# A change to a kernel

A Trainium2 kernel in raw Bass. Each change is traced through the code before it is run; then its result is given, and at the end why.

## The inputs

From the reference program:

~~~python
D_MODEL = 2048
BATCH = 1
SEQ = 256
DEPTH = 1
N_MIXERS = 4
GROUP_WIDTH = D_MODEL // N_MIXERS
N_HEADS_GLA = 4
N_HEADS_GDN = 4
N_POOL_GROUPS = 4
N_HEADS_FOX = 4
HEAD_DIM = GROUP_WIDTH // 4
GLA_KEY_DIM = HEAD_DIM // 2
GLA_GATE_RANK = 16
GLA_GATE_TAU = 16.0
GDN_CONV = 4
POOL_WINDOWS = (2, 4, 8, 16)
POOL_GROUP_DIM = GROUP_WIDTH // N_POOL_GROUPS
CHUNK = 64
FOX_BLOCK = 128
D_FF = 256 * int(math.ceil(8 * D_MODEL / 3 / 256))
FFN_CONV = 3
EPS = 1e-6
IN_SPLITS = (
    N_HEADS_GLA * GLA_KEY_DIM,
    N_HEADS_GLA * GLA_KEY_DIM,
    GROUP_WIDTH,
    GROUP_WIDTH,
    GLA_GATE_RANK,
    3 * GROUP_WIDTH,
    GROUP_WIDTH,
    N_HEADS_GDN,
    N_HEADS_GDN,
    GROUP_WIDTH,
    GROUP_WIDTH,
    GROUP_WIDTH,
    GROUP_WIDTH,
    N_HEADS_FOX,
)
IN_WIDTH = sum(IN_SPLITS)
SPLIT_IDX = tuple(sum(IN_SPLITS[:i + 1]) for i in range(len(IN_SPLITS) - 1))
HEAD_DIM_2 = 64
NSA_HEADS = 16
NSA_KV_HEADS = 2
NSA_HPG = NSA_HEADS // NSA_KV_HEADS
NEG = -1e30
def setup_inputs(seed=0):
    out = dict(first_inputs(seed))
    for name, value in second_inputs(seed + 1).items():
        if name != "x":
            out[name + "_2"] = value
    return out
def setup_inputs(seed=0):
    import zlib
    import numpy as np
    out = dict(_drawn_inputs(seed))
    spreads = {}
    factors = {'gla_w_lr': 3.4,
     'gla_b_lr': 8.0,
     'gla_norm': 4.491,
     'gdn_a_log': 6.163,
     'gdn_norm': 5.134,
     'pool_scale': 3.726,
     'fox_f_bias': 116.848,
     'ffn_conv_b': 8.0,
     'attn_norm_2': 7.218,
     'cmp_pos_k_2': 8.0,
     'sinks_2': 38.136,
     'ffn_norm_2': 41.7,
     'final_norm_2': 22.082,
     'cmp_pos_v_2': 8.0}
    for name, (base, spread) in spreads.items():
        noise = np.random.default_rng([zlib.crc32(name.encode()), seed]).standard_normal(out[name].shape)
        drawn = base * np.exp(spread * noise) if base else spread * noise
        out[name] = jnp.asarray(drawn.astype(out[name].dtype))
    for name, factor in factors.items():
        out[name] = (out[name] * factor).astype(out[name].dtype)
    return out
~~~

## The kernel

This version passes the check below. Parts that the changes do not touch are left out, as marked.

~~~python
from contextlib import ExitStack
import concourse.bass as bass
import numpy as np
from concourse import mybir
ALU = mybir.AluOpType
ACT = mybir.ActivationFunctionType
F32 = mybir.dt.float32
I32 = mybir.dt.int32
U32 = mybir.dt.uint32
X_AXIS = mybir.AxisListType.X
P = 128
T = 256
NT = T // P
D = 2048
KT = D // P
# ... lines 16 to 19 left out
DK = 64
CH = 64
SUB = 16
# ... lines 23 to 91 left out
    at, off = {}, 0
    for name, c in cols.items():
        at[name] = (off, c.shape[1])
        off += c.shape[1]
    return at, np.concatenate([np.asarray(c, np.float32) for c in cols.values()], axis=1)
# ... lines 97 to 116 left out
        self.eng, self.at, self.own, self.n, self.turn = eng, at, own, {}, None
    def __call__(self, ins, name=None, wait=True):
# ... lines 119 to 125 left out
        self.per, self.turn, self.before = per, i, dict(self.n)
# ... lines 127 to 132 left out
def build(nc, a, out, scratch, shifted):
    ctx = ExitStack()
    sb = lambda n, s, d=F32: ctx.enter_context(nc.sbuf_tensor(n, s, d))
    sems = {}
    def sem(name):
        name = STEP_OF[name][0] if name in STEP_OF else name
        if name not in sems:
            sems[name] = ctx.enter_context(nc.semaphore(name))
        return sems[name]
    def at(name, n):
        return sem(name), n + STEP_OF[name][1] if name in STEP_OF else n
# ... lines 144 to 153 left out
    hT = sb("hT", [P, KT, T])
# ... lines 155 to 162 left out
    ps = ctx.enter_context(nc.psum_tensor("ps", [P, 8, NB], F32))
    flat_proj = proj[:].rearrange("p t n -> p (t n)")
    def carve(base, sizes):
        views, off = {}, 0
        for name, shape in sizes.items():
            n = int(np.prod(shape))
            v = base[:, off:off + n]
            if len(shape) == 2:
                v = v.rearrange("p (a b) -> p a b", b=shape[1])
            elif len(shape) == 3:
                v = v.rearrange("p (a b c) -> p a b c", b=shape[1], c=shape[2])
            views[name] = v
            off += n
        assert off <= base.shape[1], (off, base.shape)
        return views
    fox = carve(arena[:], {
        "q": (4, T), "k": (4, T), "z": (1, 8), "e": (1, 8), "l": (1, 8), "cum": (1, 8), "decay": (4, 384), "logit": (4, 384),
        "max": (1, 8), "sum": (1, 8), "rec": (1, 8), "pT": (4, 384)})
    pool = carve(hT[:].rearrange("p k t -> p (k t)"), {"u": (4, T + 16), "w": (4, T + 16), "w2": (4, T + 16), "pw": (4, P), "w_lr": (1, T)})
# ... lines 182 to 185 left out
    mod = carve(arena[:], {"ring": (4, 2, MB), "acc": (4, MB)})
    mod |= carve(arena[:, 4608:], {"late": (4, 2, MB)})
    MOD_UNITS = KT // 2
    MOD_EARLY = 10 * MOD_UNITS
    flat_hT = hT[:].rearrange("p k t -> p (k t)")
    pair_buf = lambda n: (gla["pair"][:, 0], flat_hT[:, 0:1024], gla["pair"][:, 1], flat_hT[:, 1024:2048])[n]
    pair_view = lambda n: pair_buf(n).rearrange("p (s b t) -> p s b t", s=8, b=T // SUB)
    key_blocks = lambda t, i: proj[:, t, POOL_U + 512 * i:POOL_U + 512 * (i + 1)].rearrange("p (c m) -> p c m", c=4)
    far_scratch = proj[:, :, POOL_U + 1536:POOL_U + 1920]
    far_k = lambda i: far_scratch[:, :, 32 * i * (i - 1):32 * i * (i + 1)].rearrange("p g (c s) -> p g c s", c=4)
    far_q = proj[:, :, GLA_Q:GLA_Q + 192].rearrange("p g (c b t) -> p g c b t", c=4, b=SUBS - 1)
    gate_pairs = gates[:].rearrange("p g (q b n) -> p (g q) b n", b=2, n=NB)
    w_lr = pool["w_lr"][0:16, 0, :]
    gla = carve(arena[:], {
        "q": (2, T), "k": (2, T), "gate": (4, T), "lr": (1, T), "z": (2, T), "e": (2, T), "b": (2, T), "pair": (2, 2048),
        "v": (4, 512), "att": (2, T), "qe": (2, T), "ke": (2, T), "ke_tok": (8, P), "state": (2, P)})
    TURNS = [(FOX_Q, P, 2, "act"), (FOX_Q + 256, P, 2, "act"), (FOX_K, P, 2, "vec"), (FOX_K + 256, P, 2, "vec"),
             (POOL_U, P, 2, "vec"), (POOL_U + 256, P, 2, "vec"),
             (GLA_Q, P, 2, "act"), (GLA_K, P, 2, "vec"), (GLA_G, P, 2, "act"), (GLA_G + 256, P, 2, "act"), (GLA_LR, 16, 1, "vec")]
    TURNS += [(GDN_QKV + 256 * j, P, 2, "vec") for j in range(6)] + [(GDN_G, P, 2, "act"), (GDN_G + 256, P, 2, "act")]
    FOX_T, POOL_T, GLA_T, GDN_T = 0, 4, 6, 11
    def turn_taken(g):
        who = TURNS[g][3]
        return sem("turn_" + who), sum(t[3] == who for t in TURNS[:g + 1])
    gdn = carve(arena[:], {
        "in": (12, 260), "conv": (12, T), "gate": (4, T), "sq": (8, T), "beta": (1, 8), "z": (1, 8), "e": (1, 8), "l": (1, 8), "u1": (1, 8),
        "g": (1, 8), "cum": (1, 8), "ecum": (1, 8), "fac": (2, 8), "decay": (1, 4), "state": (4, P), "new": (4, P), "u": (8, P)})
    part_y = arena[:, 11776:12800].rearrange("p (t n) -> p t n", t=NT)
    gdn |= carve(flat_proj, {"rows": (8, P), "erows": (8, P), "dT": (8, P), "LT": (8, P), "off": (8, P), "inv": (8, P), "invT": (8, P),
                             "X": (8, P), "attnT": (8, P), "wT": (8, P), "kb": (4, T)})
    gdn |= carve(hT[:].rearrange("p k t -> p (k t)"), {"k_end": (2, 8, P), "k_w": (8, P), "v_b": (8, P)})
    ffn = carve(arena[:], {"y": (1, NB), "y2": (2, NB), "gate": (4, T), "act": (2, 4, T)})
    p2 = flat_proj[:, 0:NT * W2].rearrange("p (t n) -> p t n", t=NT)
    DOWN = FF // P // SLOTS
    BRANCHES = ("slc", "win", "cmp", "ban")
    UNITS = [(t, br) for t in range(NT) for br in BRANCHES]
    NU = len(UNITS)
# ... lines 223 to 229 stand in the diff
        "w2": (2, P), "gate": (6, 16), "least": (NU, 2), "sum": (NU, 2), "sink": (NU, 2), "esink": (NU, 2)})
    kv_twice = yT[:].rearrange("p k t -> p (k t)")[:, 0:20 * P].rearrange("p (s m) -> p s m", m=P)
    TWICE = (KC, VC, KSL, KW, KB)
    rel = sb("rel", [32, 32])
    bias_rows = arena[0:32, 4 * 3 * MB:4 * 3 * MB + 384]
    KCOL = (KSL, KW, KB)
    VCOL = (VSL, VW, VB)
    HEADS, TOP = 8, 16
    PICKS = HEADS * TOP
    SIDES = 2 * HEADS
    peer = carve(arena[:], {"q": (2, 2, T), "score": (HEADS, 2, P), "sum": (1, TOP * TOP), "hot": (TOP, TOP), "val": (2, TOP), "at_f": (2, TOP),
                            "hi_f": (1, TOP), "lo_f": (1, TOP), "e1": (1, TOP), "e2": (1, TOP)})
    later = gates[:, 0, :].rearrange("p (c n) -> p c n", n=P)
    spare = flat_proj[:, 4 * D:]
    peer |= carve(spare, {"best": (2 * HEADS, TOP), "h": (1, 2 * PICKS), "weight": (1, 2 * PICKS), "keys": (2, P), "keysT": (2, P), "h16": (1, 16), "total": (1, 2 * HEADS),
                          "at_u": (2, TOP), "pick_u": (1, TOP), "part_u": (1, TOP), "expert": (1, 2 * PICKS)})
    GS = NT * HEADS
    EARLY = 4
    U_ROW = lambda g, r: r if g == 0 else TOP * (2 * g - 1) + 2 * r
    V_ROW = lambda g, r: TOP * (2 * g + 1) + (r if g == GS - 1 else 2 * r + 1)
    def by_pe(g):
        return tuple(range(0, TOP, 2)) if g == GS - 1 else tuple(r for r in range(TOP) if r % 4 != 3)
    DIAGS = [sum(len(by_pe(i)) for i in range(g)) for g in range(GS + 1)]
    v_added = lambda g: row_free(V_ROW(g, by_pe(g)[-1]))
    diag = gates[:, 1, 0:12 * P].rearrange("p (s m) -> p s m", m=P)
    out_gain = hT[:].rearrange("p k t -> p (k t)")[:, 0:D]
    row_slots = [flat_proj[:, D * s:D * (s + 1)] for s in range(4)] + [arena[:, 4608 + D * s:4608 + D * (s + 1)] for s in range(4)]
    ROWS = len(row_slots)
    row_in = lambda n: at(f"row{n % ROWS}", 16 * (n // ROWS + 1))
# ... lines 259 to 263 left out
    def _(sp):
        def load(name, dst, src):
            sp.dma_start(dst, src).then_inc(sem(name), 16)
# ... lines 267 to 283 left out
        def stream(view, blk, n, tail, col0=0):
            with sp.Fori(0, n) as i:
                for s in range(SLOTS):
                    slot_load(view, blk * SLOTS, s, False, bass.ds(i * NB + col0, NB), NB, i * SLOTS)
            if tail:
                for s in range(SLOTS):
                    slot_load(view, (blk + n) * SLOTS, s, False, slice(n * NB + col0, n * NB + col0 + tail), tail)
# ... lines 291 to 294 left out
        def in2_loads(first, end):
            for b in range(first, end):
                w = min(NB, W2 - NB * b)
                for q in range(SLOTS):
                    slot_load(w1v["w_in_2"], (BLK["in2"] + b) * SLOTS, q, False, slice(NB * b, NB * b + w), w)
# ... lines 300 to 332 left out
        with sp.Fori(0, 11) as i:
# ... lines 334 to 337 left out
        with sp.Fori(0, DOWN) as i:
# ... lines 339 to 343 left out
        for m, name in enumerate(("cmp_w1_k_2", "cmp_w1_v_2")):
            load("cmp_w_in", hyb["w1"][:, m], a[name].rearrange("(j p) n -> p j n", p=P))
        for m, name in enumerate(("cmp_w2_k_2", "cmp_w2_v_2")):
            for c in range(2):
                load("cmp_w_in", hst["w2"][:, m, DK * c:DK * (c + 1)], a[name])
        sp.wait_ge(*at("bias_saved", 32))
        load("bias_in", hyb["bias"], bass.AP(shifted.tensor, P - 1, [[383, P], [P * 384, 32], [1, T]]))
# ... lines 351 to 357 left out
        for t in range(NT):
            for half in range(2):
                cols = slice(D // 2 * half, D // 2 * (half + 1))
# ... lines 361 to 364 left out
    def _(pool_eng):
        def mod_load(cols, j):
            pool_eng.dma_start(mod["ring"][:, j % 4], w_mod[:, 2 * j:2 * j + 2, cols]).then_inc(sem(f"mod_slot{j % 4}"), 16)
        for j in range(4):
            mod_load(slice(0, MB), j)
        pool_eng.memset(gates[:], 0.0).then_inc(sem("gates_zero"), 1)
        for j in range(4, MOD_UNITS):
            pool_eng.wait_ge(*at("mod_used", j - 3))
            mod_load(slice(0, MB), j)
        with pool_eng.Fori(1, 10) as i:
# ... lines 375 to 392 left out
        for g, win in enumerate(WINS):
            src = (pw, pw2)[g % 2]
            plink(pool_eng.tensor_tensor(src[:, g, 16:32], src[:, g, 16:32], inv[:, g, :], ALU.mult))
            plink(pool_eng.tensor_scalar(src[:, g, 32:N], src[:, g, 32:N], 1.0 / win, None, ALU.mult))
# ... lines 397 to 405 left out
        def q_in(i, past):
            for k, col in enumerate((QA, QB)):
                ins = pool_eng.tensor_copy(hyb["q_in"][:, k], p2[:, :, bass.ds(i * P + (col + P * past), P)])
            ins.then_inc(sem("q_in"), 1)
        def scaled(i, past, u):
            t, br = UNITS[u]
            n = {"cmp": (7, 15)[t]}.get(br, P * (t + 1))
            pool_eng.wait_ge(*at("att_fac", at_unit(i, past, u + 1)))
            p = hyb["p"][:, u % 4, :, 0:n]
            pool_eng.tensor_tensor(p, p, hst["sum"][:, u, :].unsqueeze(2).to_broadcast([P, 2, n]), ALU.mult).then_inc(sem("att_p"), 1)
        def head_pair(i, past, more=True):
            for u in range(NU):
                scaled(i, past, u)
                if u == 0 and more:
                    pool_eng.wait_ge(*(at("att_turned", at_unit(i, past, -3)) if past else at("q_turned", 1)))
                    q_in(i, past + 1)
        pool_eng.wait_ge(*at("kv_twice", 1))
        q_in(0, 0)
        head_pair(0, 0)
        with pool_eng.Fori(0, 6) as i:
            head_pair(i, 1)
        head_pair(0, 7, False)
# ... lines 428 to 442 left out
    def _(act):
        link = Chain(act, at, "act_chain")
# ... lines 445 to 447 left out
        def norm(n, scaled=True):
# ... lines 449 to 456 left out
            act.activation(xs[:, 1], x[:, 1], ACT.Copy, scale=stat[:, 7:8]).then_inc(sem("xs_act"), 1)
        def norm_cols(n, scale, shift):
            for g in range(0, 8, 2):
                act.wait_ge(*at("hT_turned", n * 8 + g + 1))
                for k in range(2):
                    f = 2 * g + k
                    ins = act.activation(hT[:, f, :], ps[:, g % 4, T * k:T * (k + 1)], ACT.Identity, scale=scale[:, f:f + 1],
                                         bias=shift[:, f:f + 1] if shift is not None else 0.0)
                ins.then_inc(sem("hT_act"), 1)
        def raw_cols(n, g, bank, scale):
            act.wait_ge(*at("hT_turned", 16 + 4 * (n - 2) + g + 1))
            for k in range(KS):
                f = KS * g + k
                ins = act.activation(hT[:, f, :], ps[:, bank + k // 2, T * (k % 2):T * (k % 2 + 1)], ACT.Copy, scale=scale[:, f:f + 1])
            ins.then_inc(sem("hT_act"), 1)
        def evac(blk, n, dst, tail, tiles=1, col0=0, scale=None):
            def one(turn, cols, b, w):
                act.wait_ge(*at("unit_used", turn + SLOTS * (blk + b + 1)))
                pair = 2 * (b % 2)
                if scale is None:
                    ins = act.copy(dst[:, 0:tiles, cols], ps[:, pair:pair + tiles, 0:w])
                else:
                    ins = act.activation(dst[:, 0, cols], ps[:, pair, 0:w], ACT.Copy, scale=scale)
                ins.then_inc(sem("evac_act"), 1)
            with act.Fori(0, n // 2) as i:
                for b in range(2):
                    one(i * (2 * SLOTS), bass.ds(i * (2 * NB) + b * NB + col0, NB), b, NB)
            if n % 2:
                one(0, slice((n - 1) * NB + col0, n * NB + col0), n - 1, NB)
            if tail:
                one(0, slice(n * NB + col0, n * NB + col0 + tail), n, tail)
# ... lines 488 to 493 left out
        for g in range(8):
            act.wait_ge(*at("hT_turned", g + 1))
            act.copy(hT[:, 2 * g:2 * g + 2, :], ps[:, g % 4, :].rearrange("p (k t) -> p k t", k=2)).then_inc(sem("hT_raw"), 1)
        for q in range(SLOTS):
            act.wait_ge(*at("mod_cols", q + 1))
            for f in range(KS * q, KS * q + 2):
                ins = act.activation(hT[:, f, :], hT[:, f, :], ACT.Identity, scale=mod_col[:, 16 + f:17 + f], bias=mod_col[:, f:f + 1])
# ... lines 501 to 509 left out
        def log1p_exp(n, e, out):
            act.wait_ge(*at("abs_z", n + 1))
            link(act.activation(e, e, ACT.Exp, scale=-1.0), "exp_z")
            link(act.activation(out, e, ACT.Ln, bias=1.0), "ln_z")
        act.wait_ge(*at("mod_used", MOD_EARLY))
        for j in range(2):
            act_turn(act.activation(fox["q"][:, 2 * j:2 * j + 2, :], taken(FOX_T + j).rearrange("p (h t) -> p h t", h=2), ACT.Copy, scale=HD ** -0.5))
# ... lines 517 to 527 left out
        for g in range(4):
            act.wait_ge(*at("pool_y", 1))
            act.activation(yT[:, 8 + g, :], ps[:, 5 + g // 2, T * (g % 2):T * (g % 2 + 1)], ACT.Copy, scale=vc("pool_scale", g))\
# ... lines 531 to 533 left out
        act_turn(act.activation(gla["q"], taken(GLA_T).rearrange("p (h t) -> p h t", h=2), ACT.Copy, scale=DK ** -0.5))
# ... lines 535 to 551 left out
        def head_norm(m, sq):
# ... lines 553 to 556 left out
            link(act.activation(sq, ps[:, 4:6, :].rearrange("p a b -> p (a b)"), ACT.Ln, bias=stat[:, 30:31], scale=1.0 / HD), "o_ln")
            act.activation(sq, sq, ACT.Exp, scale=-0.5).then_inc(sem("o_root"), 1)
        head_norm(0, gla["pair"].rearrange("p a b -> p (a b)")[:, 0:1024])
# ... lines 560 to 569 left out
        for i in range(12):
            ins = act.activation(gdn["conv"][:, i, :], gdn["in"][:, i, 1:T + 1], ACT.Copy, scale=vc("gdn_conv", i))
# ... lines 572 to 580 left out
        act.activation(gdn["sq"], gdn["sq"], ACT.Exp, scale=-0.5).then_inc(sem("qk_root"), 1)
# ... lines 582 to 587 left out
        for c2 in range(2):
            r = slice(CH * c2, CH * (c2 + 1))
# ... lines 590 to 593 left out
        for n in range(8):
            src = ps[:, n // 4, P * (n % 4):P * (n % 4 + 1)]
            for c2 in range(2):
                act.activation(gdn["k_end"][:, c2, n, :], src, ACT.Copy, scale=gdn["fac"][:, c2, n:n + 1])
            ins = act.activation(gdn["k_w"][:, n, :], src, ACT.Copy, scale=gsm("u1")[:, n:n + 1])
# ... lines 599 to 625 left out
        def conv_group(i):
            act.wait_ge(*at("unit_used", i * 8 + SLOTS * (BLK["up"] + 1)))
            act.wait_ge(*at("up_free", i + 1))
            for f in range(4):
                act.activation(ffn["gate"][:, f, :], ps[:, f, 0:T], ACT.Identity, scale=vcols[:, 2, bass.ds(i * 4 + f, 1)],
# ... lines 631 to 633 left out
        with act.Fori(0, 10) as i:
# ... lines 635 to 641 left out
            act.copy(ffn["act"][:, j], act_store[:, 4 * j:4 * j + 4, :]).then_inc(sem("staged"), 1)
        with act.Fori(2, DOWN - 1, 2) as i:
            for par in range(2):
                act.wait_ge(*at("unit_used", i * SLOTS + SLOTS * (BLK["down"] - 1 + par)))
                act.copy(ffn["act"][:, par], act_store[:, bass.ds(i * 4 + 4 * par, 4), :]).then_inc(sem("staged"), 1)
        act.wait_ge(*at("unit_used", SLOTS * (BLK["down"] + DOWN - 2)))
        act.copy(ffn["act"][:, 0], act_store[:, 4 * (DOWN - 1):4 * DOWN, :]).then_inc(sem("staged"), 1)
        for g in range(4):
            raw_cols(2, g, 2 * g, vc("attn_norm", 0, 16))
        act.wait_ge(*at("x_done", 5))
        norm(2, scaled=False)
        act.wait_ge(*at("x_done", 6))
        norm(3, scaled=False)
        act.wait_ge(*at("xs_vec", 3))
        evac(BLK["in2"], 6, p2, W2 - 6 * NB, scale=stat[:, 8:9])
        act.wait_ge(*at("evac_vec", EVB["out2"] + 2))
        act.wait_ge(*at("evac_act", EVB["out2"] + 2))
        for t in range(NT):
            act.activation(hst["gate"][:, 3 * t:3 * t + 3, :], p2[:, t, GATE:GATE + 48].rearrange("p (h b) -> p b h", b=3), ACT.Sigmoid)\
               .then_inc(sem("gate_sig"), 1)
        for m in range(2):
            act.wait_ge(*at("cmp_hid", m + 1))
            act.activation(hyb["hid"][:, m, :], ps[:, 2 + m, 0:30], ACT.Gelu_apprx_tanh).then_inc(sem("cmp_gelu"), 1)
        def softmax_exp(i, past, u):
            t, br = UNITS[u % NU]
            n = {"cmp": (7, 15)[t]}.get(br, P * (t + 1))
            act.wait_ge(*at("att_max", at_unit(i, past, u + 1)))
            if br == "ban":
                act.activation(hst["esink"][:, u % NU, :], hst["sink"][:, u % NU, :], ACT.Exp)
            for h in range(2):
                ins = act.activation(hyb["p"][:, u % 4, h, 0:n], ps[:, u % 4, T * h:T * h + n], ACT.Exp, bias=hst["least"][:, u % NU, h:h + 1], scale=-1.0,
# ... lines 673 to 682 stand in the diff
            if more and u in (2, 3):
                q_out(u - 2)
            if past or u >= 2:
# ... lines 686 to 692 stand in the diff
        for u in range(2):
            softmax_exp(0, 0, u)
        def attended(i, past, k, u):
            act.wait_ge(*at("att_pv", at_unit(i, past, u + 2)))
            act.copy(yT[:, bass.ds(i + (past + 8 * k), 1), :], ps[:, 6 + k, 0:T].unsqueeze(1)).then_inc(sem("att_out"), 1)
        def head_pair(i, past, more=True):
            for u in range(NU):
                if u + 2 < NU or more:
                    softmax_exp(i, past, u + 2)
                turned_out(i, past, u, more)
                if u < 2 and past:
                    attended(i, past - 1, u, NU - 2 + u)
        head_pair(0, 0)
        with act.Fori(0, 6) as i:
            head_pair(i, 1)
        head_pair(0, 7, False)
        for k in range(2):
            attended(0, 7, k, NU - 2 + k)
        act.wait_ge(*at("att_out", 17))
        act.dma_start(peer["keys"], a["peer_subkeys_2"].rearrange("s n d -> n s d")).then_inc(sem("keys_in"), 16)
        residual_evac(BLK["out2"], EVB["out2"], lambda i: raw_cols(3, i, 4 + 2 * (i % 2), vc("ffn_norm2", 0, 16)) if i < 3 else None)
        raw_cols(3, 3, 6, vc("ffn_norm2", 0, 16))
        act.wait_ge(*at("x_done", 7))
        norm(4, scaled=False)
        def best_exp(g):
            act.wait_ge(*at("best_shift", g + 1))
            w = peer["weight"][:, 0, TOP * g:TOP * (g + 1)]
            act.activation(w, w, ACT.Exp, accum_out=peer["total"][:, 0, g:g + 1]).then_inc(sem("best_exp"), 1)
        def last_norm(t):
            for half in range(2):
                cols = slice(D // 2 * half, D // 2 * (half + 1))
                act.wait_ge(*at("x_done", 8 + 2 * t + half))
                act.activation(xs[:, t, cols], x[:, t, cols], ACT.Square, accum_out=stat[:, 2 * half + t:2 * half + t + 1]).then_inc(sem("squares"), 1)
            act.wait_ge(*at("mean_sq", 6 + t))
            act.activation(stat[:, 4 + t:5 + t], stat[:, 2 + t:3 + t], ACT.Sqrt, scale=1.0 / D, bias=stat[:, 30:31]).then_inc(sem("root"), 1)
        def take_head(h):
            if h % 2:
                act.wait_ge(*at("unit_used", SLOTS * (BLK["wq"] + h // 2 + 1)))
            else:
                act.wait_ge(*at("wq_even", h // 2 + 1))
            pair = 4 + 2 * (h % 2)
            act.copy(peer["q"][:, h % 2], ps[:, pair:pair + 2, 0:T]).then_inc(sem("wq_out"), 1)
            act.wait_ge(*at("keys_scored", h + 1))
            if h == 0:
                act.wait_ge(*at("xs_scaled", 1))
            scored = ps[:, pair:pair + 2, T:2 * T].rearrange("p t (s n) -> p t s n", s=2)
            act.activation(peer["score"][:, h], scored[:, 0], ACT.Copy, scale=stat[:, 6:7]).then_inc(sem("score_out"), 1)
            act.activation(later[:, 2 * h:2 * h + 2, :], scored[:, 1], ACT.Copy, scale=stat[:, 7:8]).then_inc(sem("later_out"), 1)
# ... lines 741 to 746 left out
        for g in range(GS):
# ... lines 748 to 753 left out
            for j, r in enumerate(by_pe(g)):
                act.activation(diag[:, j, :], ident, ACT.Copy, scale=peer["weight"][:, 0, TOP * g + r:TOP * g + r + 1]).then_inc(sem("diag_out"), 1)
# ... lines 756 to 764 left out
    def _(pe):
# ... lines 766 to 772 left out
        def mod_sums(used, first, n, dst, fresh):
            pe.wait_ge(*at("mod_used", used))
            for j in range(n):
                ins = pe.matmul(dst[:, j:j + 1], flat_acc[:, P * (first + j):P * (first + j + 1)], ones[:, 0:1], start=fresh, stop=True, skip_group_check=True)
# ... lines 777 to 796 left out
        def project(lhs, blk, ev, n, tail, by_vec=True, begin=None):
# ... lines 798 to 815 left out
            if alone < n - n % 2:
                with pe.Fori(alone // 2, n // 2) as i:
# ... lines 818 to 836 left out
        for q in range(SLOTS):
# ... lines 838 to 840 left out
            for b in range(SLOTS):
                pe.wait_ge(sem(f"slot{b}"), 16 * (q + 1))
                for k in range(KS):
                    for t in range(NT):
                        ins = pe.matmul(ps[:, 2 * b + t, 0:FIRST], hT[:, KS * q + k, P * t:P * (t + 1)], ring[:, b, k, 0:FIRST],
                                        start=(q == 0 and k == 0), stop=(q == SLOTS - 1 and k == KS - 1), skip_group_check=True)
                ins.then_inc(sem("unit_used"), 1)
        project(hT, BLK["in1"] + SLOTS, EVB["in1"] + SLOTS, 7, W1 - SLOTS * FIRST - 7 * NB, by_vec=False)
# ... lines 849 to 916 left out
        def out1_unit(u, bank, start=False, stop=False):
# ... lines 918 to 942 left out
        for n in range(4):
            g, half = n // 2, n % 2
            d = pair_view(n)
            dst = ps[:, 4 + g, 0:T].rearrange("p (b t) -> p b t", t=SUB)[:, :, 8 * half:SUB]
            pe.wait_ge(*at("pair_q", n + 1))
            for s in range(8):
                key = 8 * half + s
                ins = pe.matmul(dst, tb("spread")[:, SUB - 1 - key:SUB - 1 - key + P], d[:, s], start=(key == 0), stop=(key == SUB - 1), skip_group_check=True)
# ... lines 951 to 954 left out
        for c in range(4):
            for h in range(4):
                g, r = h // 2, slice(CH * (h % 2), CH * (h % 2) + CH)
                dst = ps[:, 6 + h % 2, T * g + CH * c:T * g + CH * (c + 1)]
                ins = pe.matmul(dst, gla["v"][r, c, P * h:P * (h + 1)], gla["att"][r, g, CH * c:CH * (c + 1)],
                                start=True, stop=(c == 0), skip_group_check=True)
                if c > 0:
                    if h == 0:
                        pe.wait_ge(*at("gla_state", c))
                    ins = pe.matmul(dst, gla["state"][r, g, :], gla["qe"][r, g, CH * c:CH * (c + 1)],
# ... lines 965 to 976 left out
        head_norm(0, gla["pair"].rearrange("p a b -> p (a b)")[:, 0:1024])
# ... lines 978 to 980 left out
        tok = lambda n: slice(P * (n // 4), P * (n // 4 + 1))
# ... lines 982 to 1051 left out
        for n in range(8):
            dst = slice(P * (n % 4), P * (n % 4 + 1))
            pe.matmul(ps[:, 4 + n // 4, dst], gdn["invT"][:, n, :], gdn["v_b"][:, n, :], start=True, stop=True)
            ins = pe.matmul(ps[:, 6 + n // 4, dst], gdn["k_w"][:, n, :], gdn["invT"][:, n, :], start=True, stop=True)
# ... lines 1056 to 1059 left out
        for c in range(4):
# ... lines 1061 to 1072 left out
            for h in range(4):
                dst = ps[:, 6 + h % 2, T * (h // 2) + CH * c:T * (h // 2) + CH * (c + 1)]
                ins = pe.matmul(dst, new[:, h, :], gdn["attnT"][:, 4 * t + h, CH * c2:CH * (c2 + 1)], start=True, stop=(c == 0), skip_group_check=True)
                if c > 0:
                    ins = pe.matmul(dst, gdn["state"][:, h, :], gdn["conv"][:, h, CH * c:CH * (c + 1)], start=False, stop=True, skip_group_check=True)
# ... lines 1078 to 1090 left out
        def up_group(i, last=False):
            for m, free in enumerate(("gate_free", "up_free")):
                pe.wait_ge(sem(free), i + 1)
                for s in range(SLOTS):
# ... lines 1095 to 1097 left out
                    for k in range(KS):
                        for f in range(4):
                            ins = pe.matmul(ps[:, 4 * m + f, 0:T], ring[:, s, k, P * f:P * (f + 1)], hT[:, KS * s + k, :],
# ... lines 1101 to 1109 left out
        with pe.Fori(0, 10) as i:
# ... lines 1111 to 1124 left out
        with pe.Fori(1, DOWN - 2, 2) as i:
            down_group(i, 0, 1, False, False)
            down_group(i, 1, 0, False, False)
        down_group(0, DOWN - 2, 1, False, False)
        down_group(0, DOWN - 1, 0, False, True)
        def in2_cols(b, q):
            if b == 0:
                for g in ((0, 1), (2, 3), (), ())[q]:
                    pe.wait_ge(*at("x_done", 2 + g))
                    raw_turn(2, g, 2 * g)
                pe.wait_ge(*at("hT_act", 8 + q + 1))
        project(hT, BLK["in2"], EVB["in2"], 6, W2 - 6 * NB, begin=(2, in2_cols))
        pe.wait_ge(*at("evac_act", EVB["out2"] + 2))
        pe.wait_ge(*at("evac_vec", EVB["out2"] + 2))
        pe.wait_ge(*at("kv_twice", 1))
        for i, bank in enumerate((0, 1, 4, 5, 6)):
            for g in range(2):
                for t in range(NT):
                    ins = pe.transpose(ps[:, bank, T * g + P * t:T * g + P * (t + 1)], kv_twice[:, 4 * i + 2 * t + g, :], ident)
            ins.then_inc(sem("kv_turned"), 1)
        pe.wait_ge(*at("cmp_w_in", 16 * 6))
        for m in range(2):
            pe.wait_ge(*at("xk", 4 * m + 4))
            for j in range(16):
                half, c = j // 8, 8 * (j // 8) + j % 8
                ins = pe.matmul(ps[:, 2 + m, 0:30], hyb["w1"][:, m, j, :], hyb["xk"][:, 4 * half + 2 * m:4 * half + 2 * m + 2, c:c + 113:8], start=(j == 0), stop=(j == 15))
            ins.then_inc(sem("cmp_hid"), 1)
        pe.wait_ge(*at("cmp_gelu", 2))
        pe.matmul(ps[:, 0, 0:30], hst["w2"][:, 0, :], hyb["hid"][:, 0, :], start=True, stop=True)
        for g in range(2):
# ... lines 1155 to 1177 stand in the diff
            return ins
        def turn_p(i, past, u, more):
            t, br = UNITS[u]
            if past or u >= 2:
                pe.wait_ge(*at("att_pT", at_unit(i, past, u)))
            if more and u in (2, 3):
                if u == 2:
                    pe.wait_ge(*at("q_in", i + (past + 2)))
                turn_q(u - 2)
            pe.wait_ge(*at("att_p", at_unit(i, past, u + 1)))
            for h in range(2):
                for k in range(1 if br == "cmp" else t + 1):
                    n = (7, 15)[t] if br == "cmp" else P
                    q = h if br == "cmp" else (t + 1) * h + k
                    ins = pe.transpose(ps[0:n, 4 + u % 2, P * q:P * (q + 1)], hyb["p"][:, u % 4, h, P * k:P * k + n], ident)
            ins.then_inc(sem("att_turned"), 1)
        def values(i, past, u):
            t, br = UNITS[u]
            g = past // 4
            pe.wait_ge(*at("att_pT", at_unit(i, past, u + 2)))
            if u == 0:
                pe.wait_ge(*at("att_out", i * 2 + 2 * past if past else 1))
            if u == 3:
                pe.wait_ge(*at("att_out", i * 2 + (2 * past + 1)))
            dst = ps[:, 7 if br == "ban" else 6, P * t:P * (t + 1)]
            for h in range(2):
                cols = slice(DK * (1 - h), DK * (1 - h) + P)
                for k in range(1 if br == "cmp" else t + 1):
                    first = br in ("slc", "ban") and h == 0 and k == 0
                    if br == "cmp":
                        n = (7, 15)[t]
                        v, w = hyb["v_cmp"][0:n, g, cols], hyb["pT"][0:n, u % 2, h, :]
                    else:
                        v, w = hyb["v"][:, ("slc", "win", "ban").index(br), 2 * k + g, cols], hyb["pT"][:, u % 2, (t + 1) * h + k, :]
                    ins = pe.matmul(dst, v, w, start=first, stop=(br in ("cmp", "ban") and h == 1 and (br == "cmp" or k == t)))
# ... lines 1213 to 1221 stand in the diff
                    values(i, past - 1, NU - 1)
        pe.wait_ge(*at("q_in", 1))
        for k in range(2):
# ... lines 1225 to 1232 stand in the diff
        head_pair(0, 3)
        head_pair(0, 4)
        with pe.Fori(0, 2) as i:
            head_pair(i, 5)
        head_pair(0, 7, False)
        values(0, 7, NU - 1)
        pe.wait_ge(*at("att_out", 17))
        def peer_cols(g):
            pe.wait_ge(*at("added", 4 + g + 1))
            if g >= 2:
                pe.wait_ge(*at("hT_act", 12 + g - 1))
            raw_turn(3, g, 4 + 2 * (g % 2))
        def out2_cols(b, q):
            if b and q == 1:
                peer_cols(b - 1)
        project(yT, BLK["out2"], EVB["out2"], 4, 0, begin=(4, out2_cols))
        def score_head(h):
            pe.wait_ge(*at("wq_out", h + 1))
            for t in range(NT):
                for side in range(2):
                    ins = pe.matmul(ps[:, 4 + 2 * (h % 2) + t, T + P * side:T + P * (side + 1)], peer["q"][:, h % 2, side, P * t:P * (t + 1)], peer["keysT"][:, side, :],
                                    start=True, stop=True)
            ins.then_inc(sem("keys_scored"), 1)
        def ask_head(h, more):
            if h == 1:
                pe.wait_ge(*at("hT_act", 16))
                pe.wait_ge(*at("keys_in", 16))
                pe.wait_ge(*at("evac_act", EVB["out2"] + 2 + 3))
                for side in range(2):
                    ins = pe.transpose(ps[:, 0, P * side:P * (side + 1)], peer["keys"][:, side, :], ident)
                ins.then_inc(sem("keys_turned"), 1)
                pe.wait_ge(*at("keys_out", 1))
            if h >= 2:
                pe.wait_ge(*at("wq_out", h - 1))
                pe.wait_ge(*at("later_out", h - 1))
            for s in range(SLOTS):
                if h == 0:
                    if s == 2:
# ... lines 1271 to 1274 left out
                for k in range(KS):
                    for f in range(2):
                        col = P * (2 * (h % 2) + f)
                        ins = pe.matmul(ps[:, 4 + 2 * (h % 2) + f, 0:T], ring[:, s, k, col:col + P], hT[:, KS * s + k, :],
# ... lines 1279 to 1285 left out
            if not more:
# ... lines 1287 to 1305 left out
    def _(vec):
        link = Chain(vec, at, "vec_chain")
# ... lines 1308 to 1321 left out
        def norm_cols(n, scale, shift):
            for g in range(1, 8, 2):
                vec.wait_ge(*at("hT_turned", n * 8 + g + 1))
                for k in range(2):
                    f = 2 * g + k
                    bank = ps[:, g % 4, T * k:T * (k + 1)]
                    if shift is not None:
                        ins = vec.tensor_scalar(hT[:, f, :], bank, scale[:, f:f + 1], shift[:, f:f + 1], ALU.mult, ALU.add)
                    else:
                        ins = vec.tensor_scalar(hT[:, f, :], bank, scale[:, f:f + 1], None, ALU.mult)
                ins.then_inc(sem("hT_vec"), 1)
        def evac(blk, n, dst, tail, scale):
            def one(turn, cols, b, w):
                vec.wait_ge(*at("unit_used", turn + SLOTS * (blk + b + 1)))
                vec.tensor_scalar(dst[:, 1, cols], ps[:, 2 * (b % 2) + 1, 0:w], scale, None, ALU.mult).then_inc(sem("evac_vec"), 1)
            with vec.Fori(0, n // 2) as i:
                for b in range(2):
                    one(i * (2 * SLOTS), bass.ds(i * (2 * NB) + b * NB, NB), b, NB)
            if n % 2:
                one(0, slice((n - 1) * NB, n * NB), n - 1, NB)
            if tail:
                one(0, slice(n * NB, n * NB + tail), n, tail)
# ... lines 1344 to 1355 left out
        def mod_blocks(first, n, dst, off, fresh):
            with vec.Fori(0, n) as i:
                link.begin(i, vec_chain=MOD_UNITS, mod_used=MOD_UNITS)
                for j in range(MOD_UNITS):
                    mod_unit(first, j, dst[:, bass.ds(i * MB + off, MB)], fresh, "ring", i * 32)
# ... lines 1361 to 1366 left out
        for q in range(SLOTS):
            ks = slice(KS * q, KS * (q + 1))
# ... lines 1369 to 1382 left out
            for f in range(KS * q + 2, KS * q + 4):
                ins = vec.tensor_scalar(hT[:, f, :], hT[:, f, :], mod_col[:, 16 + f:17 + f], mod_col[:, f:f + 1], ALU.mult, ALU.add)
# ... lines 1385 to 1396 left out
        link(vec.scalar_tensor_tensor(out=fox["e"], in0=fox["z"], scalar=-1.0, in1=fox["z"], op0=ALU.mult, op1=ALU.max), "abs_z")
# ... lines 1398 to 1403 left out
        link(vec.scalar_tensor_tensor(out=fox["z"], in0=fox["z"], scalar=0.0, in1=fox["l"], op0=ALU.min, op1=ALU.subtract), "fox_lf")
# ... lines 1405 to 1408 left out
        for b in range(2):
            rows = ps[:, 5 + b, :].rearrange("p (h t k) -> p h t k", h=2, t=2)
            hh = slice(2 * b, 2 * b + 2)
# ... lines 1412 to 1414 left out
        for h in range(4):
            bank = (4, 7)[h % 2]
            vec.wait_ge(*at("fox_score", h + 1))
            for t in range(NT):
                r = slice((0, P)[t], (P, 3 * P)[t])
# ... lines 1420 to 1429 left out
        for t in range(NT):
            r = slice((0, P)[t], (P, 3 * P)[t])
# ... lines 1432 to 1444 left out
        link(vec.scalar_tensor_tensor(out=gla["e"], in0=gla["z"], scalar=-1.0, in1=gla["z"], op0=ALU.mult, op1=ALU.max), "abs_z")
        vec.wait_ge(*at("ln_z", 2))
        link(vec.scalar_tensor_tensor(out=gla["z"], in0=gla["z"], scalar=0.0, in1=gla["e"], op0=ALU.min, op1=ALU.subtract))
# ... lines 1448 to 1462 left out
        def pair(n):
# ... lines 1464 to 1470 left out
        def pair_diff(n):
            d, late, early = pair(n)
# ... lines 1473 to 1485 left out
        for i in range(1, SUBS):
            for h in range(2):
                r = slice(CH * h, CH * (h + 1))
# ... lines 1489 to 1494 left out
        for n in range(4):
            d, late, early = pair(n)
# ... lines 1497 to 1509 left out
        for c in range(3):
            vec.wait_ge(*at("gla_dstate", c + 1))
            for h in range(4):
                g, r = h // 2, slice(CH * (h % 2), CH * (h % 2) + CH)
# ... lines 1514 to 1527 left out
        head_norm(0, gla["pair"].rearrange("p a b -> p (a b)")[:, 0:1024], gla["gate"], "gla_norm", 0)
# ... lines 1529 to 1534 left out
        link(vec.scalar_tensor_tensor(out=gdn["e"], in0=gdn["z"], scalar=-1.0, in1=gdn["z"], op0=ALU.mult, op1=ALU.max), "abs_z")
# ... lines 1536 to 1544 left out
        link(vec.scalar_tensor_tensor(out=gdn["z"], in0=gdn["z"], scalar=0.0, in1=gdn["g"], op0=ALU.max, op1=ALU.add))
        vec.wait_ge(*at("gdn_alog", 1))
        link(vec.scalar_tensor_tensor(out=by_tile(gsm("g")), in0=by_tile(gsm("z")), scalar=-1.0,
                                      in1=gdn["decay"].to_broadcast([P, NT, 4]), op0=ALU.mult, op1=ALU.mult), "gdn_g")
# ... lines 1549 to 1554 left out
        def out1_part(i, units, bank, name):
            vec.wait_ge(*at("unit_used", SLOTS * BLK["out1"] + units))
            r = slice(NB * i, NB * (i + 1))
# ... lines 1558 to 1568 left out
        link(vec.scalar_tensor_tensor(out=q4, in0=q4, scalar=HD ** -0.5, in1=gdn["sq"][:, 0:4, :], op0=ALU.mult, op1=ALU.mult), "qk_norm")
# ... lines 1570 to 1580 left out
        for c2 in range(2):
            r = slice(CH * c2, CH * (c2 + 1))
# ... lines 1583 to 1590 left out
        for j in range(2):
            r = slice(NB * j, NB * (j + 1))
# ... lines 1593 to 1603 left out
        for t in range(2):
            r = slice(P * t, P * (t + 1))
            link(vec.tensor_tensor(gdn["conv"][:, 0:4, r], gdn["conv"][:, 0:4, r], gdn["erows"][:, 4 * t:4 * t + 4, :], ALU.mult), "q_decayed")
        link(vec.tensor_tensor(gdn["off"], gdn["LT"], wide(f"level{LEVELS[1]}"), ALU.mult), "inv_off")
        for lv in range(1, len(LEVELS)):
# ... lines 1609 to 1612 left out
            for j in range(2):
                r = slice(NB * j, NB * (j + 1))
# ... lines 1615 to 1643 left out
        def residual_add(blk, ev, gate):
            for i in range(4):
                c, end = (OUT1_LAST[i][0], OUT1_LAST[i][2]) if gate is not None else (i, SLOTS * (i + 1))
                r = slice(NB * c, NB * (c + 1))
# ... lines 1648 to 1665 left out
        def conv_group(i, past=0):
# ... lines 1667 to 1683 left out
        with vec.Fori(0, 7) as i:
            link.begin(i, vec_chain=1, gate_free=1, up_free=1)
            conv_group(i, 4)
        link.end(7)
        link(vec.tensor_tensor(vc("attn_norm", 0, 16), vc("attn_norm", 0, 16), vc("norm_final", 0, 16), ALU.mult))
        vec.wait_ge(*at("gate_out", 4))
        vec.wait_ge(*at("unit_used", SLOTS * (BLK["down"] + DOWN)))
        for n in range(4):
            r = slice(NB * n, NB * (n + 1))
            for t in range(NT):
                ins = vec.tensor_tensor(ffn["y2"][:, t, :], ps[:, 2 * n + t, :], gates[:, 1, r], ALU.mult)
            link(ins)
            link(vec.tensor_tensor(x[:, :, r], x[:, :, r], ffn["y2"], ALU.add), "x_done")
        norm(2, scaled=False)
        vec.tensor_copy(stat[:, 8:10], stat[:, 6:8])
        vec.wait_ge(*at("norm_in", 16))
        vec.wait_ge(*at("hT_turned", 20))
        for t in range(NT):
            ins = vec.scalar_tensor_tensor(out=x[:, t], in0=x[:, t], scalar=stat[:, 6 + t:7 + t], in1=gates[:, 0, :], op0=ALU.mult, op1=ALU.mult)
        link(ins, "x_done")
        norm(3, scaled=False)
        vec.tensor_tensor(stat[:, 8:10], stat[:, 8:10], stat[:, 6:8], ALU.mult).then_inc(sem("xs_vec"), 1)
        vec.wait_ge(*at("xs_vec", 3))
        evac(BLK["in2"], 6, p2, W2 - 6 * NB, stat[:, 9:10])
        for k, name in enumerate(("att_exp", "att_turned", "att_pT", "att_pv", "att_out")):
            vec.memset(stat[:, 17 + k:18 + k], 0.0).then_inc(sem(name), 1)
        vec.wait_ge(*at("evac_act", EVB["out2"] + 2))
        vec.wait_ge(*at("evac_vec", EVB["out2"] + 2))
        for i, col in enumerate(TWICE):
            for t in range(NT):
                src = p2[:, t, col:col + 2 * DK].rearrange("p (g d) -> p g d", g=2).unsqueeze(2).to_broadcast([P, 2, 2, DK])
# ... lines 1715 to 1722 stand in the diff
        link(ins)
        for m in range(2):
            vec.wait_ge(*at("kv_turned", m + 1))
            src = ps[:, m, :].rearrange("p (g b j o) -> p (g b) j o", g=2, j=8, o=2)
            for half in range(2):
                dst = hyb["xk"][:, 4 * half + 2 * m:4 * half + 2 * m + 2, :].rearrange("p g (b j) -> p (g b) j", j=8)
                pos = vc(("pos_k", "pos_v")[m], 8 * half, 8).unsqueeze(1).to_broadcast([P, 32, 8])
                for o, r in enumerate((slice(0, DK), slice(DK, P))):
                    link(vec.tensor_tensor(dst[r], src[r, :, :, o], pos[r], ALU.add), "xk")
        for kind in range(3):
            vec.wait_ge(*at("kv_turned", kind + 3))
            ins = vec.tensor_copy(hyb["kT"][:, 2 * kind:2 * kind + 2, :], ps[:, 4 + kind, :].rearrange("p (g t) -> p g t", g=2))
        vec.wait_ge(*at("cmp_kv", 1))
        vec.tensor_copy(hyb["kc"], ps[:, 0, 0:30].rearrange("p (g c) -> p g c", g=2))
        link(vec.tensor_copy(hyb["v_cmp"][0:NCMP, :, DK:2 * DK], ps[0:NCMP, 1, 0:P].rearrange("p (g d) -> p g d", g=2)), "kv_out")
        vec.wait_ge(*at("gate_sig", 2))
        for t in range(NT):
            link(vec.tensor_scalar(hst["gate"][:, 3 * t, :], hst["gate"][:, 3 * t, :], tb("cmp_valid")[:, t:t + 1], None, ALU.mult))
        def row_max(i, past, u):
            t, br = UNITS[u % NU]
            n = {"cmp": (7, 15)[t]}.get(br, P * (t + 1))
            vec.wait_ge(*at("att_score", at_unit(i, past, u + 1)))
            m = hst["least"][:, u % NU, :]
            off = P * (1 - t)
            cols = slice(off + 31, T, 16) if br == "cmp" else slice(off, off + n)
            bias = hyb["bias"][:, bass.ds(i * 2 + (2 * (past + u // NU) + (16 if br == "ban" else 0)), 2), cols]
            scores = ps[:, u % 4, :].rearrange("p (h k) -> p h k", h=2)[:, :, 0:n]
            link(vec.scalar_tensor_tensor(out=scores, in0=scores, scalar=-1.0, in1=bias, op0=ALU.mult, op1=ALU.add))
            if br == "ban":
                sink = small[:, bass.ds(i * 2 + (2 * (past + u // NU) + 12), 2)]
                link(vec.tensor_reduce(m, scores, X_AXIS, ALU.min))
                link(vec.scalar_tensor_tensor(out=m, in0=sink, scalar=-1.0, in1=m, op0=ALU.mult, op1=ALU.min))
                link(vec.tensor_tensor(hst["sink"][:, u % NU, :], m, sink, ALU.add), "att_max")
            else:
                link(vec.tensor_reduce(m, scores, X_AXIS, ALU.min), "att_max")
        def weigh(i, past, u):
            t, br = UNITS[u]
            vec.wait_ge(*at("att_exp", at_unit(i, past, u + 2)))
            s = hst["sum"][:, u, :]
            if br == "ban":
                link(vec.tensor_tensor(s, s, hst["esink"][:, u, :], ALU.add))
                link(vec.reciprocal(s, s), "att_fac", wait=False)
            else:
                gate = hst["gate"][:, 3 * t + ("cmp", "slc", "win").index(br), bass.ds(i * 2 + 2 * past, 2)]
                link(vec.reciprocal(s, s))
                link(vec.tensor_tensor(s, s, gate, ALU.mult), "att_fac", wait=False)
        nb = UNITS.count((0, "ban")) + UNITS.count((1, "ban"))
        def head_pair(i, past, more=True):
            for u in range(NU):
                weigh(i, past, u)
                if u + 3 < NU or more:
                    row_max(i, past, u + 3)
# ... lines 1775 to 1777 left out
        head_pair(0, 0)
        with vec.Fori(0, 6) as i:
            link.begin(i, vec_chain=NU + 2 * nb + nb + (NU - nb), att_max=NU, att_fac=NU)
            head_pair(i, 1)
        link.end(6)
        head_pair(0, 7, False)
# ... lines 1784 to 1792 left out
        def top16(n, scores, values, places):
            for half in range(2):
                r = slice(8 * half, 8 * half + 8)
# ... lines 1796 to 1805 left out
        def choose_sides(g):
            t, h = g // HEADS, g % HEADS
            vec.wait_ge(*at("later_out" if t else "score_out", h + 1))
            scores = peer["score"][:, h] if t == 0 else later[:, 2 * h:2 * h + 2, :]
# ... lines 1810 to 1848 left out
        def join(t):
            vec.wait_ge(*v_added(HEADS * (t + 1) - 1))
            for half in range(2):
                cols = slice(D // 2 * half, D // 2 * (half + 1))
# ... lines 1853 to 1856 left out
        def last_norm(t):
# ... lines 1858 to 1860 left out
            for half in range(2):
                cols = slice(D // 2 * half, D // 2 * (half + 1))
# ... lines 1863 to 1924 left out
~~~

## The check

Each version is built for the chip and then run in the instruction-level simulator with its race detector on. The run must end, and the outputs must be finite and agree with the reference within bounds. A version can fail by a data race, a semaphore race, a deadlock, NaN or inf, wrong values, a read of memory that it has not written, or a refusal by the build. The simulator fills memory that was never written with NaN and refuses most reads of bytes that still belong to an earlier tile.

## Change 1, to the kernel above

~~~diff
--- before.py
+++ after.py
@@ -223,7 +223,7 @@
     at_unit = lambda i, past, u: i * NU + (past * NU + u)
     kv_head = lambda past, u: (past + u // NU) // 4
     hyb = carve(arena[:], {"bias": (32, T), "v": (3, 4, 192), "pT": (2, 4, P)})
-    hyb |= carve(hT[:].rearrange("p k t -> p (k t)"), {"xk": (8, P), "kT": (6, T), "q": (2, 2, T), "hid": (2, 30), "kc": (2, 15)})
+    hyb |= carve(hT[:].rearrange("p k t -> p (k t)"), {"xk": (8, P), "kT": (6, T), "q": (2, T), "hid": (2, 30), "kc": (2, 15)})
     hyb |= carve(flat_proj[:, NT * W2:], {"w1": (2, 16, P), "v_cmp": (2, 192), "q_in": (2, NT, P)})
     hyb["p"] = hyb["w1"].rearrange("p a b c -> p (a b c)")[:, 0:8 * T].rearrange("p (s h t) -> p s h t", s=4, h=2)
     hst = carve(vrows[:].rearrange("p a b -> p (a b)"), {
@@ -673,10 +673,7 @@
                                      accum_out=hst["sum"][:, u % NU, h:h + 1])
             ins.then_inc(sem("att_exp"), 1)
         def q_out(k):
-            for h in range(2):
-                r = slice(DK * h, DK * (h + 1))
-                ins = act.activation(hyb["q"][r, k, h, :], ps[r, 4 + k, T:2 * T], ACT.Copy, scale=DK ** -0.5)
-            ins.then_inc(sem("q_out"), 1)
+            act.activation(hyb["q"][:, k, :], ps[:, 4 + k, T:2 * T], ACT.Copy, scale=DK ** -0.5).then_inc(sem("q_out"), 1)
         def turned_out(i, past, u, more):
             t, br = UNITS[u]
             act.wait_ge(*at("att_turned", at_unit(i, past, u + 2)))
@@ -686,7 +683,6 @@
                 act.wait_ge(*at("att_pv", at_unit(i, past, u)))
             r, n = {"cmp": ((7, 15)[t], 2)}.get(br, (P, 2 * (t + 1)))
             act.copy(hyb["pT"][0:r, u % 2, 0:n, :], ps[0:r, 4 + u % 2, 0:P * n].rearrange("p (a b) -> p a b", b=P)).then_inc(sem("att_pT"), 1)
-        act.wait_ge(*at("q_zero", 1))
         act.wait_ge(*at("q_turned", 1))
         for k in range(2):
             q_out(k)
@@ -1155,23 +1151,28 @@
             ins = pe.matmul(ps[0:NCMP, 1, DK * g:DK * (g + 1)], hyb["hid"][:, 1, NCMP * g:NCMP * (g + 1)], hst["w2"][:, 1, 0:DK], start=True, stop=True)
         ins.then_inc(sem("cmp_kv"), 1)
         pe.wait_ge(*at("kv_out", 1))
-        def score(i, past, u):
+        def score(i, past, u, h, second):
             t, br = UNITS[u % NU]
             g = kv_head(past, u)
-            if past or u >= 4:
+            if not second and (past or u >= 4):
                 pe.wait_ge(*at("att_exp", at_unit(i, past, u - 2)))
-            if u in (NU, NU + 3):
+            if not second and u in (NU, NU + 3):
                 pe.wait_ge(*at("q_out", i * 2 + (2 * past + 3 + u // (NU + 3))))
-            for h in range(2):
-                if br == "cmp":
-                    n = (7, 15)[t]
-                    keys = hyb["kc"][:, g, 0:n]
-                else:
-                    n = P * (t + 1)
-                    keys = hyb["kT"][:, 2 * ("slc", "win", "ban").index(br) + g, 0:n]
-                dst = ps[:, u % 4, T * h:T * h + n]
-                ins = pe.matmul(dst, hyb["q"][:, int(br == "ban"), h, P * t:P * (t + 1)], keys, start=True, stop=True)
-            ins.then_inc(sem("att_score"), 1)
+            if br == "cmp":
+                n = (7, 15)[t]
+                keys = hyb["kc"][:, g, 0:n]
+            else:
+                n = P * (t + 1)
+                keys = hyb["kT"][:, 2 * ("slc", "win", "ban").index(br) + g, 0:n]
+            r = slice(DK * h, DK * (h + 1))
+            ins = pe.matmul(ps[:, u % 4, T * h:T * h + n], hyb["q"][r, int(br == "ban"), P * t:P * (t + 1)], keys[r], start=True, stop=True)
+            if second:
+                ins.then_inc(sem("att_score"), 1)
+            return ins
+        def half_scores(i, past, u, n):
+            for v, h in (((u, 0), (u + 1, 1)), ((u + 1, 0), (u, 1)))[n]:
+                ins = score(i, past, v, h, n)
+            return ins
         def turn_q(k):
             for t in range(NT):
                 ins = pe.transpose(ps[:, 4 + k, T + P * t:T + P * (t + 1)], hyb["q_in"][:, k, t, :], ident)
@@ -1213,9 +1214,12 @@
             ins.then_inc(sem("att_pv"), 1)
         def head_pair(i, past, more=True):
             for u in range(NU):
-                if u + 4 < NU or more:
-                    score(i, past, u + 4)
+                ahead = u % 2 and (u + 3 < NU or more)
+                if ahead:
+                    half_scores(i, past, u + 3, 0)
                 turn_p(i, past, u, more)
+                if ahead:
+                    half_scores(i, past, u + 3, 1)
                 if u:
                     values(i, past, u - 1)
                 elif past:
@@ -1225,8 +1229,10 @@
             ins = turn_q(k)
         ins.then_inc(sem("q_turned"), 1)
         pe.wait_ge(*at("q_out", 2))
-        for u in range(4):
-            score(0, 0, u)
+        for u in (0, 2):
+            half_scores(0, 0, u, 0).then_inc(sem("first_half"), 1)
+            pe.wait_ge(*at("first_half", u // 2 + 1))
+            half_scores(0, 0, u, 1)
         head_pair(0, 0)
         with pe.Fori(0, 2) as i:
             head_pair(i, 1)
@@ -1715,8 +1721,7 @@
                 ins = vec.tensor_copy(kv_twice[:, 4 * i + 2 * t:4 * i + 2 * t + 2, :].rearrange("p g (c d) -> p g c d", c=2), src)
         link(ins, "kv_twice")
         vec.memset(hyb["v"], 0.0)
-        vec.memset(hyb["v_cmp"], 0.0)
-        link(vec.memset(hyb["q"], 0.0), "q_zero")
+        link(vec.memset(hyb["v_cmp"], 0.0))
         for kind in range(3):
             for t in range(NT):
                 ins = vec.tensor_copy(hyb["v"][:, kind, 2 * t:2 * t + 2, DK:2 * DK], p2[:, t, VCOL[kind]:VCOL[kind] + 2 * DK].rearrange("p (g d) -> p g d", g=2))
~~~

### Trace

1. Diff hunks in order.
- `hyb["q"]` shrinks from (2, 2, T) to (2, T); `hid` and `kc` move down 512 columns in hT.
- `q_out(k)` becomes one 128-row activation from `ps[:, 4 + k, T:2 * T]`, one `q_out` increment as before.
- The ScalarE wait on `q_zero` is removed.
- `score` now emits one head's matmul with 64 contraction rows. `half_scores` orders two units by two heads, and `att_score` is incremented where `second` is true.
- PE `head_pair` scores two units on odd u, half before `turn_p` and half after.
- The prologue scores units 0 to 3 with a new semaphore `first_half`.
- The `q` memset goes, and the `v_cmp` memset takes the link.

2. Layout. xk takes 8*128 = 1024 columns and kT 6*256 = 1536, ending at 2560. q takes 512, ending at 3072; hid takes 60 and kc 30, ending at 3162 of 4096. The space fits. hid's new columns 3072..3131 are written after `cmp_hid`, which PE raises after the in2 matmuls that read hT. They do not overlap xk or kT.

3. Is dropping the zeros legitimate? Before, head h filled only rows 64h.. and zeros cancelled the rest. Now `q[r, ...]` is multiplied with `keys[r]`, both starting at partition 0 or 64, so the operands are legal. Rows 64..127 of kT must hold the same keys. `kv_twice` is written through `to_broadcast([P, 2, 2, DK])`, so its transposes duplicate the keys. For kc, `w2` is loaded at both `c`, which duplicates the rows too. All 128 rows of q are written by one activation. The arithmetic is sound.

4. Does the removed `q_zero` wait protect anything else? The write into q still follows `q_turned`, raised by PE after `kv_out`, and therefore after the in2 matmuls and the xk matmuls. The v_cmp memset keeps a link, so the number of linked instructions there is unchanged. Closed.

5. Row tiles in one bank. Head 0 uses rows 0..63 and head 1 uses rows 64..127, and the Trainium skill's PSUM page states that two TensorE writes from different row tiles into one bank × quadrant collide if they overlap. Prologue u=0: (0,h0) goes to bank 0 and (1,h1) to bank 1; the wait `first_half` >= 1 follows; then (1,h0) goes to bank 1 and (0,h1) to bank 0. Increments sit on the second matmul, and matmuls complete in issue order, so that wait covers both. For u=2 the banks are 2 and 3, with wait 2. In steady state, `turn_p` puts 128-row transposes between the halves, occupying both row groups. No failure is followed from this arrangement.

6. Bank reuse. At u=1 half 0 handles units 4 and 5, waiting `att_exp` >= 2 and 3. That semaphore starts at 1 from the memset, so these mean exps 0 and 1 are finished, the earlier users of banks 0 and 1. At u=3, units 6 and 7 wait for 4 and 5. At u=7 with more, units 10 and 11 wait for 8 and 9, meaning exps through 7. In the final pair u=5 and u=7 are skipped and units 4..7 are all covered. Banks are reused correctly.

7. Does `att_score` still count finished units in order? `half_scores(..., 1)` runs `((u + 1, 0), (u, 1))`, and each call does `ins.then_inc(sem("att_score"), 1)`. In the prologue, (1,h0) therefore raises it to 1 and (0,h1) to 2. VectorE's `row_max` for unit 0 waits `at_unit(0, 0, 1)` = 1. That wait is met by completion of (1,h0), a matmul into bank 1. Unit 0's head 1 matmul, writing bank 0 columns 256..383, comes afterwards and carries the second increment.

8. Could something else order them? `att_score` has no startup increment in the memset list, and any fixed offset through `STEP_OF` would not swap the two increments. The prologue's `row_max` call lines are left out, but the steady calls are printed: at vec u=1, `row_max(i, past, 4)` waits for 5. PE at u=1 raises 5 on (5,h0) and 6 on (4,h1). `row_max` reads and rewrites `ps[:, 0, :]` for both heads: unit 4 is (1, slc), n=256, all 512 columns. PE may still be writing columns 256..511. Nothing else in `row_max` or `weigh(1)` waits on that matmul. For odd units, such as 5 waiting for 6, both are complete. So every even unit races, in bank 0 or 2, and it is also a bank conflict between PE write and VectorE access.

9. Is q overwritten too soon? `q_out(0)` runs in ScalarE's `turned_out` at u=2, after `att_turned` for unit 2. Unit 6 is (1, cmp) and reads q slot 0. Formerly `score(i, past, 6)` preceded `turn_p` at u=2; now both of its matmuls are issued at u=3, half 0 before `turn_p(3)` and half 1 after it. ScalarE waits on `att_turned` for unit 2 and, before that, on `softmax_exp` of unit 4; neither follows unit 6's scores. So q slot 0 can hold the next head pair before unit 6 reads it. Likewise (7,h0) reads slot 1 after `turn_p(3)`, whose `att_turned` releases `q_out(1)`. This is a second data race, with wrong values as its consequence.

10. Deadlock check. PE at u=1 needs exps 0 and 1, then att_p(1), which comes from `weigh(1)`, ahead of `row_max(4)` on VectorE. At u=3, exp 3 comes from ScalarE's u=1 and `weigh(3)` precedes `row_max(6)`. At u=5, `weigh(5)` precedes `row_max(8)`. No cycle appears. The two `att_score` increments are on one engine in order, so no competing increments arise.

11. Weighing. The operands, layout and duplicated keys hold. The `att_score` increment for an even unit fires on the other unit's matmul, at the first even unit scored and at every later one; the q overwrite comes later in the pair. The race is present in the dependency structure regardless of timing. The forecast is a data race on the score bank between PE's head 1 matmul and VectorE's `row_max`.

Verdict before the run: it fails with a data race (chance of passing: 3 in 100).

### Result

The version failed with a data race.

~~~text
PsumBankConflict: PSUM bank conflict (core 0): DVE READ(ps) and the earlier PE WRITE(ps) both use PSUM bank 0, partitions 0-31, and nothing orders them: the earlier instruction is PE instruction #3197 and engine DVE is only synchronized with PE instructions through #3196.
Prior Instruction I-5910 :  PE Matmult out=[dt.float32@ps_set+256:[[4096, 128], [1, 128]]] in=[dt.float32@hT_set+263168:[[4096, 64], [1, 128]], dt.float32@hT_set+264704:[[4096, 64], [1, 128]]] start_tensor_calc=True stop_tensor_calc=True tile_size=(64, 128) tile_position=(64, 0)  update:S[att_score]++1
Current Instruction I-9483 : DVE TensorScalarPtr wait:S[att_score]>=1 out=[dt.float32@ps_set:[[4096, 128], [256, 2], [1, 128]]] in=[dt.float32@ps_set:[[4096, 128], [256, 2], [1, 128]], -1, dt.float32@arena_set+128:[[12800, 128], [256, 2], [1, 128]]] op0=AluOpType.mult reverse0=False op1=AluOpType.add reverse1=False apply_transpose=False is_tensor_scalar_addr=False is_scalar_tensor_tensor=True is_tensor_tensor_scan=False negate_second_output=False  update:S[vec_chain]++1
~~~

## Trying a fix

Steps 7 and 8: PE's I-5910 is (1,h0), ending at #3197, and DVE's `att_score>=1` reads bank 0, synchronized only through #3196. Each increment must end its own unit. Step 9's overwrite, the same reordering's slip, needs ScalarE to wait for the scores before `q_out`.

~~~diff
--- before.py
+++ after.py
@@ -679,4 +679,5 @@
             act.wait_ge(*at("att_turned", at_unit(i, past, u + 2)))
             if more and u in (2, 3):
+                act.wait_ge(*at("att_score", at_unit(i, past, u + 5)))
                 q_out(u - 2)
             if past or u >= 2:
@@ -1171,5 +1172,5 @@
             return ins
         def half_scores(i, past, u, n):
-            for v, h in (((u, 0), (u + 1, 1)), ((u + 1, 0), (u, 1)))[n]:
+            for v, h in (((u, 0), (u + 1, 1)), ((u, 1), (u + 1, 0)))[n]:
                 ins = score(i, past, v, h, n)
             return ins
~~~

The increments now finish units u and u + 1 in order. `q_out(0)` waits for unit 6's scores and `q_out(1)` for unit 7's. The new waits add a dependency of ScalarE's u=2 on PE's u=3; up to half 1 PE needs only exps through 3 and `att_pT` through unit 1, so no cycle forms. The remaining risk is the row tiles in steady state, separated only by transposes. A pass is likely. Chance of passing: 84 in 100.

The patched version failed with a data race.

~~~text
PsumBankConflict: PSUM bank conflict (core 0): PE WRITE(ps) and the earlier PE WRITE(ps) both use PSUM bank 0, partitions 0-31, and nothing orders them: the earlier instruction is PE instruction #3204 and engine PE is only synchronized with PE instructions through #3201. PSUM collision: two Tensor Engine matmuls from different row tiles (stationary operands at SBUF partitions 0 and 64, tiling mode 64x128) write the same PSUM bank quadrant (partitions 0-127 and 0-127) without ordering. The PE array runs different row tiles of one tiling mode concurrently; on trn2 this is NRT error 1004 (PSUM_COLLISION) at 4 or more fp32 columns per matmul and silently wrong sums at 1-2 columns. Order the two with a semaphore wait, or put them on different banks. (neuron-cc's scheduler fences such pairs, in a pass concourse does not run; Tile serializes the accesses to each PSUM bank.)
[cut]
~~~

### A second try, on top of the first

The first fault is gone; another that it hid shows. The first cause misnamed I-5910: its `ps` offset 256 and position (64, 0) make it (0,h1), the second increment. The new message, cut after its explanation, names row tiles at partitions 0 and 64 in bank 0. Counted on from I-5910, the prologue ends at #3201, `turn_p(0)` takes two transposes, and #3204 is (4,h0) at u=1. The later write is then (4,h1), issued after `turn_p(1)`. Transposes give no semaphore order, so step 5's separation, which the first try trusted, does not count; the change's two-half `head_pair` set this off. The prologue has `first_half`. A wait between halves must cover half 0: `att_turned` for unit u, raised by later PE transposes, does so without another semaphore, at every odd u.

~~~diff
--- before.py
+++ after.py
@@ -1221,4 +1221,5 @@
                 turn_p(i, past, u, more)
                 if ahead:
+                    pe.wait_ge(*at("att_turned", at_unit(i, past, u + 2)))
                     half_scores(i, past, u + 3, 1)
                 if u:
~~~

`att_turned` starts at 1, so `at_unit(i, past, u + 2)` is met once unit u's transposes are complete, as in ScalarE's own wait. PE matmuls complete in issue order, so both of half 0's are then complete too. PE waits only for work already issued, so no deadlock is added, and no increment count changes. Reused banks stay ordered through `att_exp`. A further hidden fault in the changed loop remains possible, but none is visible. Chance of passing: 88 in 100.

The patched version passed the check.

The run confirms the swap, the score waits and the `att_turned` wait together, in the simulator, not on a chip; no run tested the q waits alone or reported that overwrite. This cures the faults, giving up half 1's overlap with the transposes before it. "PE needs only exps through 3 and `att_pT` through unit 1" is false: PE also waits for `att_p`, `q_in` and `att_out`, but for none that follows ScalarE's u=2, so no cycle forms. Step 9's overwrite comes from scoring unit 6 at u=3 and finishing unit 7 after `turn_p(3)`, not from the increment order.

## Why change 1 failed

Two rules decide the case. Increment number u+1 must mean that both heads of unit u are done; before the change one `score` call issued both heads and incremented once, on the last. With matmuls completing in program order, as the Trainium skill's TensorE page states, the first try's order restores that; the change counted (u + 1, h0) ahead of (u, h1).

The second rule is hidden by the first fault: two matmuls from different row tiles of one tiling mode that write one bank × quadrant need semaphore order between them, direct or through another engine, or an explicit drain, and software has to supply it. Before the change both heads contracted over all 128 rows, zeros included, so there were no two row tiles. Queue order with transposes between did not satisfy the check; a wait on their increment did. Whether the halves would meet on a chip with those transposes between them was not run.

A chip is exposed too. By the PSUM page, a TensorE write overlapping a VectorE access in one bank × quadrant raises `PSUM_COLLISION`, with wrong reads and mostly dropped VectorE writes. How often the two would overlap here was not run.

The trace in hindsight. Step 7 decided the first fault, and its counts agree with the message.

Step 5 stopped too early. It accepted 128-row transposes as a separation of the row tiles, and the first try's run refused that: the prologue had a wait between its halves that covers half 0, the steady loop had none that does.

Step 10 leaves a link out where it says att_p(1) "comes from `weigh(1)`": VectorE raises `att_fac`, and Pool's `scaled` raises `att_p` after it. The chain still has no cycle there.

Step 9's second race follows from the code, but no run reported it. The patched version closes it by making ScalarE wait for unit 6's scores before `q_out(0)` and for unit 7's before `q_out(1)`. Step 8 notes the unseen prologue `row_max` calls; the first message confirms the wait for 1.

To carry over. When matmuls of two units are interleaved under one counting semaphore, list the increments in issue order and check that each value a reader waits for comes after every write of that reader's unit. Where the halves use different row tiles of one tiling mode and write one bank × quadrant, look for semaphore order or an explicit drain between them, in the loop as well as the prologue. When reads move past a handoff, recheck who may overwrite their operand.
